# A change to a kernel

A Trainium2 kernel in raw Bass. Each change is traced through the code before it is run; then its result is given, and at the end why.

## The inputs

From the reference program:

~~~python
D_MODEL = 1024
BATCH = 1
SEQ = 512
DEPTH = 1
D_FF = 2816
FOX_HEADS = 8
FOX_HEAD_DIM = 64
FOX_WIDTH = FOX_HEADS * FOX_HEAD_DIM
Q_BLOCK = 128
GLA_HEADS = 4
GLA_DK = 64
GLA_DV = 128
GLA_KEY_WIDTH = GLA_HEADS * GLA_DK
GLA_VAL_WIDTH = GLA_HEADS * GLA_DV
GLA_GATE_RANK = 16
GLA_TAU = 16.0
GLA_CHUNK = 64
NORM_EPS = 1e-6
IN_SPLITS = [FOX_WIDTH, FOX_WIDTH, FOX_WIDTH, FOX_HEADS,
             GLA_KEY_WIDTH, GLA_KEY_WIDTH, GLA_VAL_WIDTH, GLA_GATE_RANK, GLA_VAL_WIDTH,
             D_MODEL, D_MODEL]
D_IN = sum(IN_SPLITS)
IN_OFFSETS = [sum(IN_SPLITS[:i + 1]) for i in range(len(IN_SPLITS) - 1)]
kernel_name = "hybrid_fox_gla_gated_macaron"
_drawn_inputs = setup_inputs
def setup_inputs(seed: int = 0) -> dict:
    key = jax.random.key(seed)
    ks = jax.random.split(key, 24)
    L = DEPTH
    def w(k, shape, fan_in):
        return jax.random.normal(k, shape, jnp.float32) * fan_in ** -0.5
    def gain(k, n):
        return 1.0 + 0.05 * jax.random.normal(k, (L, n), jnp.float32)
    return {
        "x": jax.random.normal(ks[0], (BATCH, SEQ, D_MODEL), jnp.float32),
        "ffn1_pre_g": gain(ks[1], D_MODEL),
        "ffn1_w_gate": w(ks[2], (L, D_MODEL, D_FF), D_MODEL),
        "ffn1_w_up": w(ks[3], (L, D_MODEL, D_FF), D_MODEL),
        "ffn1_w_down": w(ks[4], (L, D_FF, D_MODEL), D_FF),
        "ffn1_post_g": gain(ks[5], D_MODEL),
        "mix_pre_g": gain(ks[6], D_MODEL),
        "w_in": w(ks[7], (L, D_MODEL, D_IN), D_MODEL),
        "b_forget": 0.1 * jax.random.normal(ks[8], (L, FOX_HEADS), jnp.float32),
        "w_alpha_up": w(ks[9], (L, GLA_GATE_RANK, GLA_KEY_WIDTH), GLA_GATE_RANK),
        "b_alpha": 0.1 * jax.random.normal(ks[10], (L, GLA_KEY_WIDTH), jnp.float32),
        "gla_norm_g": gain(ks[11], GLA_VAL_WIDTH),
        "w_branch_fox": w(ks[12], (L, FOX_WIDTH, D_MODEL), FOX_WIDTH),
        "w_branch_gla": w(ks[13], (L, GLA_VAL_WIDTH, D_MODEL), GLA_VAL_WIDTH),
        "w_out": w(ks[14], (L, D_MODEL, D_MODEL), D_MODEL),
        "mix_post_g": gain(ks[15], D_MODEL),
        "ffn2_pre_g": gain(ks[16], D_MODEL),
        "ffn2_w_gate": w(ks[17], (L, D_MODEL, D_FF), D_MODEL),
        "ffn2_w_up": w(ks[18], (L, D_MODEL, D_FF), D_MODEL),
        "ffn2_w_down": w(ks[19], (L, D_FF, D_MODEL), D_FF),
        "ffn2_post_g": gain(ks[20], D_MODEL),
    }
def setup_inputs(seed=0):
    import zlib
    import numpy as np
    out = dict(_drawn_inputs(seed))
    spreads = {}
    factors = {'ffn2_post_g': 3.743}
    for name, (base, spread) in spreads.items():
        noise = np.random.default_rng([zlib.crc32(name.encode()), seed]).standard_normal(out[name].shape)
        drawn = base * np.exp(spread * noise) if base else spread * noise
        out[name] = __import__('jax').numpy.asarray(drawn.astype(out[name].dtype))
    for name, factor in factors.items():
        out[name] = (out[name] * factor).astype(out[name].dtype)
    return out
~~~

## The kernel

This version passes the check below. Parts that the changes do not touch are left out, as marked.

~~~python
from contextlib import ExitStack
import concourse.bass as bass
from concourse import mybir
F32 = mybir.dt.float32
F32R = mybir.dt.float32r
ACT = mybir.ActivationFunctionType
ALU = mybir.AluOpType
AX = mybir.AxisListType
P = 128
N = 512
D = 1024
FF = 2816
KD, KF, TT = D // P, FF // P, N // P
HALF = D // 2
UNIT = 1024
SLOTS = 4
EPS = 1e-6
FOX_H, FOX_D = 8, 64
GLA_H, GLA_DK, GLA_DV, CHUNK = 4, 64, 128, 64
# ... lines 20 to 28 left out
FFN_UNITS = 4 * CLASSIC + STEPS * QP + KF
U_FFN1 = 0
U_MIX = U_FFN1 + FFN_UNITS
# ... lines 32 to 35 left out
FILLERS = (("q", 1), ("gq", 0), ("gq", 1), ("gk", 0), ("gk", 1), ("k", 2), ("q", 2), ("k", 3), ("q", 3),
           ("gr", 0), ("gr", 1), ("gr", 2), ("gr", 3))
FV_BANKS, GV_BANKS = (4, 5, 6, 7), (0, 1, 2, 3)
B_Z, B_S, B_PT, B_OT, B_FILL, B_GLA = 0, (4, 5), (7, 3), 0, 6, (1, 2)
# ... lines 40 to 42 left out
TOK = N // 2
BY, BW, BX = ((4, 5), (2, 3)), (6, 7), (0, 1)
T_3, T_2, T_1, T_4 = range(4)
MASKED = -1e30
T_GV, T_GQ, T_GK, T_KST = 12, 16, 18, 20
T_OG = (T_GK, T_GQ, T_GK + 1, T_GQ + 1)
T_GR = (0, 1, 2, 3)
QS, KH, KL = (0, 1), (2, 4), (3, 5)
def slot(u):
    return u % SLOTS
def arrivals(u):
    return 16 * (u // SLOTS + 1 if u < U_MIX else CLASSIC + (u - U_MIX) // SLOTS + 1)
# ... lines 55 to 58 left out
def macaron_layer(nc, h_store, x_t, g1cols, x, w1g, w1u, w1d, g1post, gmpre, w_in, b_forget, w_alpha, b_alpha,
                  gla_g, w_bf, w_bg, w_out, gmpost, g2pre, w2g, w2u, w2d, g2post, out):
    with ExitStack() as ctx:
        def sb(name, shape, dt=F32):
            return ctx.enter_context(nc.sbuf_tensor(name, shape, dt))
        def sem(name):
            return ctx.enter_context(nc.semaphore(name))
# ... lines 66 to 68 left out
        with ExitStack() as later:
            tc = later.enter_context(nc.sbuf_tensor("tc", [P, 4, 2, KD // 2, TOK], F32R))
        a_hi = sb("a_hi", [P, SLOTS, N], F32R)
        a_lo = sb("a_lo", [P, SLOTS, N], F32R)
        og = sb("og", [P, KD, N], F32R)
        with ExitStack() as later:
            pt = later.enter_context(nc.sbuf_tensor("pt", [P, 2, TT * (TT + 1), P], F32R))
        h = sb("h", [P, TT, D])
        sb("h_rest", [P, D])
        u_hi = sb("u_hi", [P, KD, N], F32R)
# ... lines 79 to 84 stand in the diff
        of_hi, of_lo = a_hi, a_lo
        xt = arena[:, KF - KD:KF, :]
        scr = sb("scr", [P, 7 * 1024])
        silu = scr[:, 0:1024].rearrange("p (b n) -> p b n", b=2)
        scaled = scr[:, 1024:2048]
        junk = scr[:, 2048:3072]
# ... lines 91 to 95 left out
        both = scr[:, 1024:3072].rearrange("p (m f n) -> p m f n", m=2, f=2)
# ... lines 97 to 110 left out
        half_sum = scr[0:FOX_D, 5888:6400]
        pair_sum = scr[:, 6400:6912]
        fsum = scr[:, 0:N]
        w_al = scr[:, N:N + 2 * P]
        msq = scr[:, 3328:5376].rearrange("p (h n) -> p h n", h=GLA_H)
        sq_hi, sq_lo = of_hi[:, GLA_H - 1, :], of_lo[:, GLA_H - 1, :]
# ... lines 117 to 119 left out
        c_neg = sb("c_neg", [P, N], F32R)
        head_sel = sb("head_sel", [P, FOX_H, 2], F32R)
# ... lines 122 to 146 left out
        bank = ctx.enter_context(nc.psum_tensor("bank", [P, 8, HALF], F32))
# ... lines 148 to 157 left out
        hi_ready, lo_ready, unit_used = sem("hi_ready"), sem("lo_ready"), sem("unit_used")
        a_hi_ready, a_lo_ready = sem("a_hi_ready"), sem("a_lo_ready")
        silu_ready, hidden_ready = sem("silu_ready"), sem("hidden_ready")
        y_done, post_ms, post_ve, post_rstd = sem("y_done"), sem("post_ms"), sem("post_ve"), sem("post_rstd")
        y_scaled, h_new = sem("y_scaled"), sem("h_new")
        pre_ms, pre_ve, pre_rstd = sem("pre_ms"), sem("pre_ve"), sem("pre_rstd")
        normed_ready, uT_ready, uT_hi, uT_lo = sem("normed_ready"), sem("uT_ready"), sem("uT_hi"), sem("uT_lo")
        consts, const_step = sem("consts"), sem("const_step")
# ... lines 166 to 171 stand in the diff
        f_act, f_dve, c_ready, bias_set = sem("f_act"), sem("f_dve"), sem("c_ready"), sem("bias_set")
        a_act, a_dve = sem("a_act"), sem("a_dve")
        scores_ready, max_ready, exp_done = sem("scores_ready"), sem("max_ready"), sem("exp_done")
        rinv_ready, probs_ready, pt_ready, pv_done = (
            sem("rinv_ready"), sem("probs_ready"), sem("pt_ready"), sem("pv_done"))
        fox_hi, fox_lo, fox_used = sem("fox_hi"), sem("fox_lo"), sem("fox_used")
        kst_ready, kst_copied = sem("kst_ready"), sem("kst_copied")
# ... lines 179 to 196 left out
        w_sum, snap_done, quad_ready, quad_silu, quad_hidden = (
            sem("w_sum"), sem("snap_done"), sem("quad_ready"), sem("quad_silu"), sem("quad_hidden"))
        steps = [(hh, qb) for hh in range(FOX_H) for qb in range(TT)]
        NS = len(steps)
        gla_steps = [("kst", 0), ("kst", 1)]
        for j in range(2):
# ... lines 203 to 208 stand in the diff
            hh, qb = steps[s]
            first, step = (qb + 1, TT + 1) if hh % 2 == 0 else ((TT + 1) * (TT - 1 - qb), TT + 2)
            return pt[:, part, first:first + step * qb + 1:step, :]
        def pt_row(part, hh, kb):
            first = (TT + 1) * kb + kb + 1 if hh % 2 == 0 else (TT + 1) * (TT - 1 - kb)
            return pt[:, part, first:first + TT - kb, :].rearrange("p b c -> p (b c)")
        def v_psum(t):
            return bank[:, FV_BANKS[t], :].rearrange("p (h d) -> p h d", h=FOX_H)
# ... lines 217 to 222 left out
        def gain(g):
            return g.rearrange("(o n) -> o n", o=1).to_broadcast([P, D])
# ... lines 225 to 228 left out
        FILL, FILLED = {}, {}
        block_no = 0
        for sl in range(NS + 4):
            for _ in range(4 if sl < 16 else (3, 3, 2, 0)[sl % 4]):
                f, k = block_no // KD, block_no % KD
                FILL.setdefault(sl, {}).setdefault(f, []).append(k)
                if k == KD - 1:
                    FILLED[sl] = f
# ... lines 237 to 239 left out
        def fill_free(f):
# ... lines 241 to 243 left out
            kind, n = FILLERS[before]
            return {"q": (q_lo, 2 * n + 2), "k": (k_lo, 2 * n + 2), "gq": (gq_out, n + 1), "gk": (gk_out, n + 1),
                    "gr": (gr_ready, n + 1)}[kind]
# ... lines 247 to 269 left out
        def raw_down(layer, n):
            src = raw_b.rearrange("p (s n) -> p s n", s=SLOTS) if n < SLOTS else raw
# ... lines 272 to 280 left out
        def _(sp):
            def free(u, i=0):
                sp.wait_ge(lo_ready, i + (u - SLOTS + 1))
            def load(u, src, dst=None, i=0):
                free(u, i)
                dst = raw[:, slot(u), :] if dst is None else dst
                sp.dma_start(dst, src).then_inc(raw_in[slot(u)], 16)
            def tiles(u):
                return raw[:, slot(u), :].rearrange("p (k c) -> p k c", k=KD)
            def first_load(j):
                f = j // 2 * P
                sp.dma_start(tiles(j), kmajor((w1g, w1u)[j % 2], slice(f, f + P))).then_inc(raw_in[slot(j)], 16)
# ... lines 293 to 387 left out
        def _(act):
# ... lines 389 to 462 left out
            def down_hi(layer, n):
# ... lines 464 to 466 left out
                nc.scalar.activation(w_hi[:, slot(u), :], raw_down(layer, n), ACT.Copy).then_inc(hi_ready, 1)
# ... lines 468 to 472 left out
            def snapshot(layer, q, n, src):
                done = 3 * (layer * QP + q)
                act.wait_ge(unit_used, str_unit(layer, q, n + 1))
                if done:
                    act.wait_ge(quad_ready, done - 3 + n + 1)
                nc.scalar.activation(snaps[:, n, :, :], src, ACT.Copy).then_inc(snap_done, 1)
            def silu_quads(layer, q, n):
                done = 3 * (layer * QP + q)
                tile = (both[:, 0, 0, 0:TOK], both[:, 0, 1, :], both[:, 0, 0, TOK:N])[n]
                src = tile
# ... lines 483 to 486 left out
                else:
                    src = bank[:, BY[q % 2][0], 0:TOK]
                    act.wait_ge(unit_used, str_unit(layer, q, STEPS))
                    act.wait_ge(quad_hidden, done)
                nc.scalar.activation(tile, src, ACT.Silu).then_inc(quad_silu, 1)
            def t_hi(layer, n, t):
                act.wait_ge(t_whole, 4 * layer + n + 1)
                nc.scalar.activation(tc[:, t, 0, :, :], t_sum[:, t, :, :], ACT.Copy).then_inc(t_hi_ready, 1)
            def ffn(u0, layer):
                for j in range(4 * CLASSIC):
                    i, jj = j // 4, j % 4
                    if layer == 0 and j == 0:
# ... lines 499 to 501 left out
                        nc.scalar.activation(rstd_all, bank[:, 4, :], ACT.Copy).then_inc(rstd_kept, 1)
                    if jj % 2 == 0:
                        src = silu[:, jj // 2, :]
                        if layer:
                            act.wait_ge(unit_used, u0 + j + 1)
                            src = bank[:, jj, :]
                        else:
                            act.wait_ge(z_scaled, j // 2 + 1)
                        nc.scalar.activation(silu[:, jj // 2, :], src, ACT.Silu).then_inc(silu_ready, 1)
# ... lines 511 to 544 left out
            def u_pair(n):
                act.wait_ge(xt_in[n], 16)
                for k in (2 * n, 2 * n + 1):
                    nc.scalar.activation(u_hi[:, k, :], xt[:, k, :], ACT.Copy, scale=g1[:, k:k + 1]).then_inc(u0_hi, 1)
            act.wait_ge(w0_in, 16)
            nc.scalar.activation(w_hi[:, 0, 0:2 * P], raw[:, 0, 0:2 * P], ACT.Copy).then_inc(w0_hi, 1)
# ... lines 551 to 553 left out
            nc.scalar.activation(w_hi[:, 0, 2 * P:UNIT], raw[:, 0, 2 * P:UNIT], ACT.Copy).then_inc(hi_ready, 1)
# ... lines 555 to 562 left out
            ffn(U_FFN1, 0)
            boundary(1, U_MIX, small_next=True)
            def heads_rounded(kind, p, src):
                for e in range(2):
                    rows = slice(FOX_D * e, FOX_D * e + FOX_D)
                    if kind == "k":
                        nc.scalar.activation(heads_of(p, KH[e])[rows], bank[rows, src, :], ACT.Copy).then_inc(k_hi, 1)
# ... lines 570 to 581 stand in the diff
                act.wait_ge(unit_used, v + 1)
                if s == 0:
                    nc.scalar.activation(small[0:SMALL, :], bank[0:SMALL, 0, :], ACT.Identity,
                                         bias=bias_small[:, :]).then_inc(small_out, 1)
                elif v in plain:
                    heads_rounded(*FIRST[s - 1], s)
                elif v == U_FV + 3:
                    for t in range(TT):
                        nc.scalar.activation(values[:, t, :, 0, :], v_psum(t), ACT.Copy).then_inc(v_hi, 1)
                elif v == U_GV + 3:
                    for t in range(TT):
# ... lines 593 to 598 stand in the diff
                    act.wait_ge(f_act, 1)
                    nc.scalar.activation(fsum[0:FOX_H, :], fsum[0:FOX_H, :], ACT.Exp, scale=-1.0).then_inc(f_act, 1)
                    act.wait_ge(f_act, 2)
                    nc.scalar.activation(fsum[0:FOX_H, :], fsum[0:FOX_H, :], ACT.Ln, bias=1.0).then_inc(f_act, 1)
                if s in (3, 4):
                    j = s - 3
# ... lines 605 to 607 left out
                if s == 4:
# ... lines 609 to 611 left out
                    nc.scalar.activation(gb, gb, ACT.Exp, scale=-1.0).then_inc(a_act, 1)
                    act.wait_ge(a_act, 2)
                    nc.scalar.activation(gb, gb, ACT.Ln, bias=1.0).then_inc(a_act, 1)
                if s == 5:
                    act.wait_ge(a_dve, 2)
                    nc.scalar.activation(ga, gb, ACT.Exp, scale=1.0 / TAU).then_inc(a_act, 1)
                if s == 6:
                    act.wait_ge(a_dve, 3)
                    kst = arena[:, T_KST:T_KST + 2, :]
                    nc.scalar.activation(kst, kst, ACT.Exp, scale=1.0 / TAU).then_inc(a_act, 1)
                split(v + 4)
            for sl in range(SLOTS_B):
                if sl < NS:
                    hh, qb = steps[sl]
                    kend = (qb + 1) * P
# ... lines 627 to 629 left out
                    nc.scalar.activation(probs[qb], bank[:, B_S[sl % 2], 0:kend], ACT.Exp,
                                         bias=neg_max[:, sl:sl + 1],
                                         accum_out=rowsum[:, sl:sl + 1]).then_inc(exp_done, 1)
                if sl in FILLED:
                    f = FILLED[sl]
                    v = U_FILL + f
                    kind, n = FILLERS[f]
                    act.wait_ge(unit_used, v + 1)
                    if kind in "kq":
                        if n >= 2:
                            act.wait_ge(scores_ready, 8 * (n - 1))
                        heads_rounded(kind, n, fill_bank(f))
                    elif kind == "gr":
                        if n:
                            act.wait_ge(gr_ready, n)
                        nc.scalar.activation(gr_tanh, bank[:, fill_bank(f), :], ACT.Tanh, scale=0.5).then_inc(gr_e, 1)
                    elif kind == "gq":
                        nc.scalar.activation(arena[:, T_GQ + n, :], bank[:, fill_bank(f), :], ACT.Copy,
                                             scale=GLA_DK ** -0.5).then_inc(gq_out, 1)
                    else:
                        nc.scalar.activation(arena[:, T_GK + n, :], bank[:, fill_bank(f), :], ACT.Copy).then_inc(gk_out, 1)
                if 2 <= sl < NS + 2:
# ... lines 652 to 657 left out
                    nc.scalar.activation(pt_block(0, s), pt_bank(s), ACT.Copy).then_inc(pt_hi, 1)
                if sl >= 8 and sl % TT == 0:
                    hh = sl // TT - 2
                    act.wait_ge(pv_done, hh + 1)
                    if hh:
                        act.wait_ge(pair_ready, hh)
                    nc.scalar.activation(half_sum, bank[FOX_D:P, B_OT, :], ACT.Copy).then_inc(half_out, 1)
                if sl >= 13 and (sl - 13) % 8 == 0:
                    p = (sl - 13) // 8
                    act.wait_ge(pair_ready, 2 * p + 2)
                    nc.scalar.activation(of_hi[:, p, :], pair_sum, ACT.Copy).then_inc(fox_hi, 1)
                if sl == 9:
                    act.wait_ge(a_dve, 5)
                    nc.scalar.activation(ga, gb, ACT.Exp, scale=-1.0 / TAU).then_inc(a_act, 1)
                for g in gla_slots.get(sl, ()):
                    kind, n = gla_steps[g]
                    if kind == "kst":
                        act.wait_ge(kst_ready, n + 1)
                        nc.scalar.activation(kst_tok[:, 2 * n:2 * n + 2, :].rearrange("p t f -> p (t f)"),
                                             gbank(g), ACT.Copy).then_inc(kst_copied, 1)
                    if kind == "attn":
# ... lines 679 to 682 left out
                        src = gbank(g).rearrange("p (t c) -> p t c", t=TT)
                        for c in range(2):
                            rows = slice(c * CHUNK, (c + 1) * CHUNK)
                            nc.scalar.activation(intra[rows, n % 2, :, rows], src[rows, :, rows], ACT.Copy).then_inc(attn_copied, 1)
                    if kind == "o":
# ... lines 688 to 692 left out
                        nc.scalar.activation(sq_hi, msq[:, n, :], ACT.Copy).then_inc(sq_hi_out, 1)
                    if kind == "ms":
                        act.wait_ge(gms_ready, n + 1)
                        nc.scalar.activation(msq[:, n, :], gbank(g), ACT.Copy).then_inc(ms_out, 1)
                if sl < NS:
                    act.wait_ge(rinv_ready, sl + 1)
                    nc.scalar.activation(probs[qb], probs[qb], ACT.Copy,
                                         scale=rinv[:, sl:sl + 1]).then_inc(probs_ready, 1)
                if sl in FILLED:
# ... lines 702 to 707 stand in the diff
                    act.wait_ge(gla_act, 1)
                    nc.scalar.activation(msq, msq, ACT.Exp, scale=-0.5).then_inc(gla_act, 1)
            act.wait_ge(pv_done, FOX_H)
            for n in range(GLA_H):
                act.wait_ge(og_ready, n + 1)
                nc.scalar.activation(og_hi[:, n, :], arena[:, T_OG[n], :], ACT.Copy).then_inc(og_hi_ready, 1)
            def four_tiles(i, last):
                for m in range(4):
                    for j in range(3):
                        v = U_GATE + 3 * m + j
                        if j < 2:
                            act.wait_ge(unit_used, i * 12 + (v + 1))
# ... lines 720 to 727 left out
                        mm = k // 3
                        second = (second_in[mm % 2], i * 32 + 16 * (mm // 2 + 1 + (mm + 1) % 2)) if k % 3 == 2 else None
# ... lines 730 to 741 left out
        def _(dve):
# ... lines 743 to 847 left out
            def quads(layer, q, n):
                snap, dst, src = ((0, both[:, :, 0, 0:TOK], x_pair), (1, both[:, :, 1, TOK:N], y_pair(q)),
# ... lines 850 to 856 left out
            def quad_scale(q, n):
# ... lines 858 to 860 left out
                src = tile
                if n < 2:
                    dve.wait_ge(quad_ready, done + (1, 3)[n])
                else:
                    src = bank[:, BY[q % 2][0], 0:TOK]
# ... lines 866 to 902 left out
            def ffn(u0, layer):
# ... lines 904 to 906 left out
                for j in range(4 * CLASSIC):
# ... lines 908 to 912 left out
                    if jj % 2 == 0 and layer == 0:
                        dve.wait_ge(unit_used, u0 + j + 1)
# ... lines 915 to 917 left out
                    if jj % 2:
                        dve.wait_ge(unit_used, u0 + j + 1)
# ... lines 920 to 972 left out
            V.memset(c_neg[:, :].bitcast(F32), 0.0)
# ... lines 974 to 977 left out
            V.tensor_copy(head_sel[:, :, :].rearrange("p h o -> p (h o)"), arena[:, 1, 0:2 * FOX_H]).then_inc(consts, 1)
# ... lines 979 to 997 left out
                                ALU.mult).then_inc(diag_ready, 1)
                token_whole(0, t)
            split(3)
            ffn(U_FFN1, 0)
            boundary(1, U_MIX)
            def heads_rest(kind, p, src):
# ... lines 1004 to 1009 stand in the diff
                    else:
                        dve.wait_ge(q_hi, 2 * p + e + 1)
                        V.scalar_tensor_tensor(heads_of(p, QS[e])[other], bank[rows, src, :], FOX_D ** -0.5,
                                               heads_of(p, QS[e])[rows].bitcast(F32), ALU.mult, ALU.subtract).then_inc(q_lo, 1)
            for s in range(INPUT):
                v = U_MIX + s
# ... lines 1016 to 1022 left out
                if s == 1:
                    dve.wait_ge(f_act, 3)
                    V.scalar_tensor_tensor(fsum[0:FOX_H, :], small[0:FOX_H, :], 0.0, fsum[0:FOX_H, :],
                                           ALU.min, ALU.subtract).then_inc(f_dve, 1)
                    dve.wait_ge(f_dve, 1)
                    V.tensor_tensor_scan(cum[0:FOX_H, :], ones[0:FOX_H, 0:1].to_broadcast([FOX_H, N]), fsum[0:FOX_H, :],
                                         0.0, ALU.mult, ALU.add).then_inc(f_dve, 1)
                    dve.wait_ge(f_dve, 2)
                    V.tensor_scalar(c_neg[0:FOX_H, :], cum[0:FOX_H, :], -1.0, None, ALU.mult).then_inc(f_dve, 1)
                    dve.wait_ge(f_dve, 3)
                    V.scalar_tensor_tensor(c_neg[32:32 + FOX_H, :], cum[0:FOX_H, :], -1.0, c_neg[0:FOX_H, :].bitcast(F32),
                                           ALU.mult, ALU.subtract).then_inc(c_ready, 1)
                if s == 4:
# ... lines 1036 to 1038 left out
                    for j in range(2):
                        for n in range(NCH):
                            cols = slice(n * CHUNK, (n + 1) * CHUNK)
                            last = V.tensor_tensor_scan(gb[:, j, cols], ones[:, 0:1].to_broadcast([P, CHUNK]), ga[:, j, cols],
# ... lines 1043 to 1055 left out
            for sl in range(SLOTS_B):
                if sl < NS:
                    kend = (steps[sl][1] + 1) * P
                    dve.wait_ge(scores_ready, sl + 1)
# ... lines 1060 to 1064 left out
                if sl in FILLED:
                    f = FILLED[sl]
                    kind, n = FILLERS[f]
                    if kind in "kq":
                        heads_rest(kind, n, fill_bank(f))
                    elif kind == "gr":
                        dve.wait_ge(gr_e, n + 1)
                        dve.wait_ge(scores_ready, 24)
# ... lines 1073 to 1078 left out
                if sl >= 8 and sl % TT == 0:
                    hh = sl // TT - 2
                    dve.wait_ge(half_out, hh + 1)
                    if hh >= 2:
                        dve.wait_ge(fox_hi, hh // 2)
                    V.tensor_tensor(pair_sum[FOX_D * (hh % 2):FOX_D * (hh % 2) + FOX_D, :], bank[0:FOX_D, B_OT, :], half_sum,
                                    ALU.add).then_inc(pair_ready, 1)
                if sl >= 13 and (sl - 13) % 8 == 0:
                    p = (sl - 13) // 8
                    dve.wait_ge(fox_hi, p + 1)
                    V.tensor_tensor(of_lo[:, p, :], pair_sum, of_hi[:, p, :].bitcast(F32), ALU.subtract).then_inc(fox_lo, 1)
                for g in gla_slots.get(sl, ()):
                    kind, n = gla_steps[g]
# ... lines 1092 to 1122 left out
                for g in gla_slots.get(sl, ()):
                    kind, n = gla_steps[g]
# ... lines 1125 to 1171 left out
        def _(pe):
            mm = nc.tensor.matmul
# ... lines 1174 to 1182 left out
            def token_product(u, t, first, final):
                s, toks = slot(u), slice(t * P, (t + 1) * P)
# ... lines 1185 to 1211 left out
            def last_tile(u0):
                toks = slice((TT - 1) * P, TT * P)
# ... lines 1214 to 1221 left out
            def first_units(b, u0, small_first=False):
                q = TT * b
                def part(j, t0, t1, final=False):
                    toks, s = slice(t0 * P, t1 * P), slot(u0 + j)
# ... lines 1226 to 1228 left out
                    dst = bank[0:m, j, toks]
# ... lines 1230 to 1251 left out
            def product(layer, q, n, m):
                u = str_unit(layer, q, n)
                b = (BY[q % 2], BW, BY[q % 2], BX, BY[q % 2], BW, BY[q % 2])[n][m]
                dst, first = bank[:, b, 0:TOK], n in (0, 1, 3)
# ... lines 1256 to 1261 left out
            def ffn(u0, layer):
# ... lines 1263 to 1267 left out
                for j in range(4, 4 * CLASSIC):
# ... lines 1269 to 1271 left out
                    feature_product(u0 + j, bank[:, j % 4, :]).then_inc(unit_used, 1)
                for q in range(QP):
                    done = 3 * (layer * QP + q)
                    for n in range(STEPS):
# ... lines 1276 to 1293 left out
                        product(layer, q, n, 1).then_inc(unit_used, 1)
                ud, a0 = U_DOWN[layer], A_FFN[layer]
                def down(k, i=0, first=False):
# ... lines 1297 to 1304 left out
                    last.then_inc(unit_used, 1)
# ... lines 1306 to 1313 left out
            def earliest_units():
                for n in range(KD // 2):
                    ks = (2 * n, 2 * n + 1)
                    for j in range(2):
                        dst, w = bank[:, j, :], [slice(k * P, (k + 1) * P) for k in range(KD)]
# ... lines 1319 to 1332 left out
                        for k in ks:
                            last = mm(dst, w_hi[:, j, w[k]], u_lo[:, k, :], start=False, stop=k == KD - 1)
                        if n == KD // 2 - 1:
                            last.then_inc(unit_used, 1)
                weights(2)
                feature_product(2, bank[:, 2, :]).then_inc(unit_used, 1)
# ... lines 1339 to 1341 left out
                mm(bank[:, 4, :], ones[:, 0:1].to_broadcast([P, P]), rstd_diag, start=True, stop=True).then_inc(rstd_spread, 1)
                weights(3)
                feature_product(3, bank[:, 3, :]).then_inc(unit_used, 1)
            ffn(U_FFN1, 0)
            first_units(1, U_MIX, small_first=True)
            pe.wait_ge(small_out, 1)
            pe.wait_ge(w_al_in, 16)
            def decay_product(j):
                mm(bank[:, B_Z, :], w_al[ALR:ALR + RANK, j * P:(j + 1) * P], small[ALR:ALR + RANK, :],
                   start=True, stop=True).then_inc(z_ready, 1)
            decay_product(0)
            for s in range(4, INPUT):
                v = U_MIX + s
# ... lines 1355 to 1358 left out
                if v == U_GV:
                    pe.wait_ge(z_out, 2)
                    pe.wait_ge(k_lo, 4)
                    pe.wait_ge(q_lo, 2)
                first, banks = (U_FV, FV_BANKS) if v < U_GV else (U_GV, GV_BANKS)
                for kk in range(2):
                    k = 2 * (v - first) + kk
                    w = slice(kk * HALF, (kk + 1) * HALF)
                    for t in range(TT):
                        toks = slice(t * P, (t + 1) * P)
                        dst = bank[:, banks[t], :]
                        mm(dst, u_hi[:, k, toks], w_hi[:, slot(v), w], start=k == 0, stop=False)
                        mm(dst, u_hi[:, k, toks], w_lo[:, slot(v), w], start=False, stop=False)
# ... lines 1372 to 1378 stand in the diff
            for sl in range(SLOTS_B):
                if sl < NS:
                    hh, qb = steps[sl]
                    kend, toks, p, e = (qb + 1) * P, slice(qb * P, (qb + 1) * P), hh // 2, hh % 2
                    dst = bank[:, B_S[sl % 2], 0:kend]
                    if sl >= 2:
                        pe.wait_ge(exp_done, sl - 1)
# ... lines 1386 to 1394 stand in the diff
                        weights(U_FILL + f)
                        pe.wait_ge(*fill_free(f))
                    last = feature_product(U_FILL + f, bank[:, fill_bank(f), :], k_tiles)
                    if k_tiles[-1] == KD - 1:
                        last.then_inc(unit_used, 1)
                for g in gla_slots.get(sl, ()):
                    kind, n = gla_steps[g]
# ... lines 1402 to 1404 left out
                    if g in (1, 2):
                        pe.wait_ge(kst_copied, g)
                    if g == 2:
                        pe.wait_ge(a_dve, 7)
                    if g == 3:
                        pe.wait_ge(k_lo, 2 * FOX_H // 2)
# ... lines 1411 to 1413 left out
                    dst = gbank(g)
                    if kind == "kst":
                        for t in (2 * n, 2 * n + 1):
                            for j in range(2):
                                c = (t % 2) * 2 * P + j * P
                                last = nc.tensor.transpose(dst[:, c:c + P], arena[:, T_KST + j, t * P:(t + 1) * P], ident[:, :])
                        last.then_inc(kst_ready, 1)
                    if kind == "attn":
                        rows = slice(64 * (n % 2), 64 * (n % 2) + 64)
                        for t in range(TT):
                            toks = slice(t * P, (t + 1) * P)
                            last = mm(dst[:, toks], arena[rows, T_GK + n // 2, toks], arena[rows, T_GQ + n // 2, toks],
                                      start=True, stop=True)
                        last.then_inc(attn_ready, 1)
                    if kind == "kv":
                        j, part_n = n // 2, n % 2
                        pe.wait_ge(kst_copied, 2)
                        for c in range(part_n, NCH - 1, 2):
                            rows = slice(CHUNK * part_n, CHUNK * part_n + CHUNK)
                            for e in range(2):
                                hh = 2 * j + e
# ... lines 1435 to 1450 left out
                    if kind == "ms":
                        pe.wait_ge(sq_lo_out, n + 1)
                        mm(dst, mean_g[:, :], sq_hi, start=True, stop=False)
                        mm(dst, mean_g[:, :], sq_lo, start=False, stop=True).then_inc(gms_ready, 1)
                if 2 <= sl < NS + 2:
# ... lines 1456 to 1459 left out
                    hh, qb = steps[s]
# ... lines 1461 to 1465 left out
                if sl >= 7 and (sl - 7) % TT == 0:
                    hh = (sl - 7) // TT
                    pe.wait_ge(pt_lo, TT * hh + TT)
                    if hh:
                        pe.wait_ge(pair_ready, hh)
# ... lines 1471 to 1479 left out
            with pe.Fori(0, KD // 4) as i:
                for m in range(4):
                    b0, v = 4 * ((m + 1) % 2), U_GATE + 3 * m
                    pe.wait_ge(merged, i * 4 + (m + TILES - 1))
                    if m == 1:
                        pe.wait_ge(fox_lo, FOX_H // 2)
                    for j in range(2):
                        weights(v + j, i, 12)
                        feature_product(v + j, bank[:, b0 + j, :]).then_inc(unit_used, 1)
                    weights(v + 2, i, 12)
                    pe.wait_ge(fox_lo, FOX_H // 2)
                    feature_product(v + 2, bank[:, b0 + 2, :], range(4), of_hi, of_lo, 0, 3).then_inc(fox_used, 1)
                    pe.wait_ge(og_lo_ready, GLA_H)
                    feature_product(v + 2, bank[:, b0 + 3, :], range(4, 8), og_hi, og_lo, 4, 7).then_inc(unit_used, 1)
            for k in range(4):
# ... lines 1495 to 1500 left out
                last.then_inc(unit_used, 1)
# ... lines 1502 to 1505 left out
        def _(pool):
            G = nc.gpsimd
            G.memset(half_neg[:, :], -0.5).then_inc(const_step, 1)
            G.memset(ident[:, :], 0.0).then_inc(const_step, 1)
            G.memset(arena[:, 0, 0:P], 0.0).then_inc(const_step, 1)
            sel = arena[:, 1, 0:2 * FOX_H]
            G.memset(sel, 0.0).then_inc(const_step, 1)
            pool.wait_ge(const_step, 4)
            G.affine_select(out=ident[:, :], in_=ident[:, :], compare_op=ALU.not_equal, fill=1.0, base=0,
                            pattern=[[-1, P]], channel_multiplier=1).then_inc(const_step, 1)
            G.affine_select(out=arena[:, 0, 0:P], in_=arena[:, 0, 0:P], compare_op=ALU.is_ge, fill=MASKED, base=0,
                            pattern=[[-1, P]], channel_multiplier=1).then_inc(const_step, 1)
            selv = sel.rearrange("p (h o) -> p h o", o=2)
            for n in range(2):
                if n:
                    pool.wait_ge(const_step, 6 + n)
                G.affine_select(out=selv, in_=selv, compare_op=ALU.not_equal, fill=1.0, base=-32 * n,
                                pattern=[[-1, FOX_H], [0, 2]], channel_multiplier=1).then_inc(const_step, 1)
            def power(n, ve, rstd, stepped, ready):
                c = slice(n, n + 1)
                pool.wait_ge(stepped, n + 1)
                G.tensor_tensor(rstd[:, c], ve[:, c], half_neg[:, :], ALU.pow).then_inc(ready, 1)
            def pre(n):
                c = slice(n, n + 1)
                pool.wait_ge(pre_ms, n + 1)
                G.tensor_scalar(ve_pre[:, c], ms_pre[:, c], EPS, None, ALU.add).then_inc(pre_ve, 1)
                power(n, ve_pre, rstd_pre, pre_ve, pre_rstd)
            def post(n, half):
                c = slice(n, n + 1)
                pool.wait_ge(post_ms, n + 1)
                if n < TT:
                    pool.wait_ge(eps_set, 1)
                    G.tensor_tensor(ve_post[:, c], ms_post[:, c], eps_pre[:, c], ALU.add).then_inc(post_ve, 1)
                else:
                    G.tensor_scalar(ve_post[:, c], ms_post[:, c], 4 * EPS if half else EPS, None, ALU.add).then_inc(post_ve, 1)
# ... lines 1541 to 1544 left out
                    pre(TT * (b + 1) + t)
            for t in range(TT):
                pre(t)
            pool.wait_ge(pre_ve, TT)
            G.tensor_scalar(eps_pre[:, :], ve_pre[:, 0:TT], 4 * EPS, None, ALU.mult).then_inc(eps_set, 1)
            pool.wait_ge(t_whole, 4)
            G.dma_start(g_post, gain(g1post)).then_inc(g_post_in, 16)
# ... lines 1552 to 1559 stand in the diff
                    rows = slice(c * CHUNK, (c + 1) * CHUNK)
                    blk = intra[rows, n % 2, :, rows]
                    G.affine_select(out=blk, in_=blk, compare_op=ALU.is_ge, fill=0.0, base=0,
                                    pattern=[[0, TT], [1, CHUNK]], channel_multiplier=-1).then_inc(attn_masked, 1)
            pool.wait_ge(og_lo_ready, GLA_H)
            pool.wait_ge(fox_lo, FOX_H // 2)
            G.dma_start(g_pre, gain(g2pre)).then_inc(g_pre_in, 16)
            G.dma_start(g_post, gain(gmpost)).then_inc(g_post_in, 16)
            between(1, False)
            pool.wait_ge(y_scaled, 2 * TT)
            G.dma_start(g_post, gain(g2post)).then_inc(g_post_in, 16)
# ... lines 1571 to 1573 left out
            G.tensor_scalar(ve_half[:, 0:1], ms_half[:, 0:1], 4 * EPS, None, ALU.add).then_inc(half_ve, 1)
            pool.wait_ge(half_ms, 2)
            pool.wait_ge(half_ve, 1)
            G.tensor_tensor(ve_half[:, 1:2], ve_half[:, 0:1], ms_half[:, 1:2], ALU.add).then_inc(half_ve, 1)
            pool.wait_ge(half_ve, 2)
            n = 3 * TT - 1
            G.tensor_tensor(rstd_post[:, n:n + 1], ve_half[:, 1:2], half_neg[:, :], ALU.pow).then_inc(post_rstd, 1)
# ... lines 1581 to 1583 left out
def kernel(**inputs):
# ... lines 1585 to 1591 left out
    for name, a in (("in_x_t", np.ascontiguousarray(x.T)), ("in_g1_cols", np.ascontiguousarray(g1.reshape(KD, P).T))):
        arrays[name] = a
        args.append(nc.dram_tensor(name, a.shape, mybir.dt.from_np(a.dtype), kind="ExternalInput").ap())
    for name in _INS:
        a = np.ascontiguousarray(inputs[name])[0]
        arrays[f"in_{name}"] = a
        args.append(nc.dram_tensor(f"in_{name}", a.shape, mybir.dt.from_np(a.dtype), kind="ExternalInput").ap())
# ... lines 1599 to 1603 left out
~~~

## The check

Each version is built for the chip and then run in the instruction-level simulator with its race detector on. The run must end, and the outputs must be finite and agree with the reference within bounds. A version can fail by a data race, a semaphore race, a deadlock, NaN or inf, wrong values, a read of memory that it has not written, or a refusal by the build. The simulator fills memory that was never written with NaN and refuses most reads of bytes that still belong to an earlier tile.

## Change 1, to the kernel above

~~~diff
--- before.py
+++ after.py
@@ -79,6 +79,8 @@
         u_lo = sb("u_lo", [P, KD, N], F32R)
         with ExitStack() as later:
             qk = later.enter_context(nc.sbuf_tensor("qk", [P, 2, 6, N], F32R))
+            later.enter_context(nc.sbuf_tensor("qk_rest", [P, T_KST - 12, N], F32))
+            q_last = later.enter_context(nc.sbuf_tensor("q_last", [P, 2, N], F32R))
         arena = sb("arena", [P, KF, N])
         og_hi, og_lo = og[:, 0:GLA_H, :], og[:, GLA_H:KD, :]
         values = og[:, :, :].rearrange("p a n -> p (a n)").rearrange("p (k h b d) -> p k h b d", k=TT, h=FOX_H, b=2)
@@ -166,6 +168,9 @@
         small_out, k_hi, k_lo, q_hi, q_lo = sem("small_out"), sem("k_hi"), sem("k_lo"), sem("q_hi"), sem("q_lo")
         v_hi, v_lo, gv_out = sem("v_hi"), sem("v_lo"), sem("gv_out")
         k_spread = [sem(f"k_spread{p}") for p in range(FOX_H // 2)]
+        c_spread = [sem(f"c_spread{p}") for p in range(FOX_H // 2)]
+        q_spread = [sem(f"q_spread{p}") for p in range(FOX_H // 2)]
+        keys_padded, queries_padded = sem("keys_padded"), sem("queries_padded")
         gq_out, gk_out, h_kept, h_back = sem("gq_out"), sem("gk_out"), sem("h_kept"), sem("h_back")
         pt_hi, pt_lo, half_out, pair_ready = sem("pt_hi"), sem("pt_lo"), sem("half_out"), sem("pair_ready")
         z_ready, z_out = sem("z_ready"), sem("z_out")
@@ -203,6 +208,8 @@
             gla_steps += [("attn", 2 * j), ("attn", 2 * j + 1), ("kv", 2 * j), ("kv", 2 * j + 1),
                           ("o", 2 * j), ("ms", 2 * j), ("o", 2 * j + 1), ("ms", 2 * j + 1)]
         cum = scr[:, 2048:2560]
+        def second_query(p, e):
+            return (of_hi, of_lo)[e][:, p, :] if p < 3 else q_last[:, e, :]
         def heads_of(p, tile):
             return qk[:, p % 2, tile, :]
         def pt_block(part, s):
@@ -570,12 +577,19 @@
                     else:
                         nc.scalar.activation(heads_of(p, QS[e])[rows], bank[rows, src, :], ACT.Copy,
                                              scale=FOX_D ** -0.5).then_inc(q_hi, 1)
+            def second_queries(p):
+                act.wait_ge(q_hi, 2 * p + 2)
+                act.wait_ge(queries_padded, 2 * p + 2)
+                for e in range(2):
+                    rows = slice(FOX_D * e, FOX_D * e + FOX_D)
+                    act.dma_start(second_query(p, e)[rows].bitcast(F32),
+                                  heads_of(p, QS[e])[rows].bitcast(F32)).then_inc(q_spread[p], 16)
             def spread_keys(p):
-                act.wait_ge(k_lo, 2 * p + 2)
+                act.wait_ge(k_hi, 2 * p + 2)
                 for e in range(2):
                     rows, other = slice(FOX_D * e, FOX_D * e + FOX_D), slice(FOX_D * (1 - e), FOX_D * (1 - e) + FOX_D)
-                    act.dma_start(qk[other, p % 2, KH[e]:KL[e] + 1, :].bitcast(F32),
-                                  qk[rows, p % 2, KH[e]:KL[e] + 1, :].bitcast(F32)).then_inc(k_spread[p], 16)
+                    act.dma_start(qk[other, p % 2, KH[e], :].bitcast(F32),
+                                  qk[rows, p % 2, KH[e], :].bitcast(F32)).then_inc(k_spread[p], 16)
             act.wait_ge(const_in, 16 * len(consts_dma))
             for s in range(INPUT):
                 v = U_MIX + s
@@ -593,6 +607,8 @@
                         nc.scalar.activation(arena[:, T_GV + t, :], bank[:, GV_BANKS[t], :], ACT.Copy).then_inc(gv_out, 1)
                 if s in (4, 6):
                     spread_keys((s - 4) // 2)
+                if s == 5:
+                    second_queries(0)
                 if s == 1:
                     act.wait_ge(small_out, 1)
                     nc.scalar.activation(fsum[0:FOX_H, :], small[0:FOX_H, :], ACT.Abs).then_inc(f_act, 1)
@@ -702,6 +718,8 @@
                     split(v + 4, second=(second_in[0], 32) if v + 4 == U_GATE + 2 else None)
                 if sl - 1 in FILLED and FILLERS[FILLED[sl - 1]][0] == "k":
                     spread_keys(FILLERS[FILLED[sl - 1]][1])
+                if sl - 1 in FILLED and FILLERS[FILLED[sl - 1]][0] == "q":
+                    second_queries(FILLERS[FILLED[sl - 1]][1])
                 if sl == NS + 4:
                     act.wait_ge(ms_out, GLA_H)
                     nc.scalar.activation(msq, msq, ACT.Ln, scale=4.0, bias=eps_t[:, :]).then_inc(gla_act, 1)
@@ -1004,6 +1022,7 @@
                 for e in range(2):
                     rows, other = slice(FOX_D * e, FOX_D * e + FOX_D), slice(FOX_D * (1 - e), FOX_D * (1 - e) + FOX_D)
                     if kind == "k":
+                        dve.wait_ge(keys_padded, 4)
                         dve.wait_ge(k_hi, 2 * p + e + 1)
                         V.tensor_tensor(heads_of(p, KL[e])[rows], bank[rows, src, :], heads_of(p, KH[e])[rows].bitcast(F32),
                                         ALU.subtract).then_inc(k_lo, 1)
@@ -1372,7 +1391,6 @@
                         last = mm(dst, u_lo[:, k, toks], w_hi[:, slot(v), w], start=False, stop=k == KD - 1)
                 last.then_inc(unit_used, 1)
             pe.wait_ge(v_lo, TT)
-            pe.wait_ge(c_ready, 1)
             read = {"kst": lambda n: (kst_copied, n + 1), "attn": lambda n: (attn_copied, 2 * n + 2),
                     "kv": lambda n: (state_ready, (NCH - 1) * (n // 2 + 1)), "o": lambda n: (on_ready, n + 1),
                     "ms": lambda n: (ms_out, n + 1)}
@@ -1386,9 +1404,11 @@
                     if e == 0 and qb == 0:
                         pe.wait_ge(q_lo, 2 * p + 2)
                         pe.wait_ge(k_spread[p], 32)
+                        pe.wait_ge(k_lo, 2 * p + 2)
+                        pe.wait_ge(c_spread[p], 32)
+                        pe.wait_ge(q_spread[p], 32)
                     mm(dst, heads_of(p, QS[e])[:, toks], heads_of(p, KH[e])[:, 0:kend], start=True, stop=False)
-                    mm(dst, heads_of(p, QS[e])[:, toks], heads_of(p, KL[e])[:, 0:kend], start=False, stop=False)
-                    mm(dst, head_sel[:, hh, 0:1].to_broadcast([P, P]), c_neg[:, 0:kend], start=False, stop=False)
+                    mm(dst, second_query(p, e)[:, toks], heads_of(p, KL[e])[:, 0:kend], start=False, stop=False)
                     mm(dst[:, qb * P:kend], ident_r[:, :], causal[:, :], start=False, stop=True).then_inc(scores_ready, 1)
                 for f, k_tiles in FILL.get(sl, {}).items():
                     if k_tiles[0] == 0:
@@ -1552,8 +1572,32 @@
             pool.wait_ge(quad_hidden, 3 * QP)
             G.dma_start(g_pre, gain(gmpre)).then_inc(g_pre_in, 16)
             between(0, True)
+            def pad_query(p):
+                for e in range(2):
+                    G.memset(second_query(p, e).bitcast(F32), 1.0).then_inc(queries_padded, 1)
+            def spread_gates(p):
+                for e in range(2):
+                    row, hh = FOX_D * (1 - e), 2 * p + e
+                    G.dma_start(qk[row:row + 2, p % 2, KL[e], :].bitcast(F32),
+                                c_neg[hh:hh + 33:32, :].bitcast(F32)).then_inc(c_spread[p], 16)
+            pool.wait_ge(unit_used, U_MIX)
+            for b in range(2):
+                for e in range(2):
+                    G.memset(qk[:, b, KL[e], :].bitcast(F32), 0.0).then_inc(keys_padded, 1)
+            for p in range(3):
+                pad_query(p)
             pool.wait_ge(c_ready, 1)
+            pool.wait_ge(keys_padded, 4)
+            spread_gates(0)
+            spread_gates(1)
             G.memset(scr[:, 1280:2304], 0.0).then_inc(intra_zeroed, 1)
+            pool.wait_ge(scores_ready, 8)
+            spread_gates(2)
+            pool.wait_ge(kst_copied, 2)
+            pad_query(3)
+            pool.wait_ge(scores_ready, 16)
+            spread_gates(3)
+            pool.wait_ge(queries_padded, FOX_H)
             for n in range(GLA_H):
                 pool.wait_ge(attn_copied, 2 * n + 2)
                 for c in range(2):
~~~

### Trace

1. The diff, hunk by hunk.
   - Allocation: `qk_rest` ([P, 8, N]) and `q_last` ([P, 2, N]) follow `qk` in the stack that closes before `arena`.
   - Semaphores: four `c_spread`, four `q_spread`, `keys_padded`, `queries_padded`.
   - `second_query(p, e)`: `of_hi`/`of_lo` tile p for p<3, `q_last[:, e]` for p=3.
   - Act: new `second_queries`; `spread_keys` waits `k_hi` and moves only `KH`.
   - Act calls: `second_queries(0)` at s=5, the others one slot after a q filler.
   - DVE: `keys_padded` ≥ 4 before the `KL` write.
   - PE: drops the `c_ready` wait; waits `k_lo`, `c_spread`, `q_spread`; the `head_sel` matmul goes, and the `KL` matmul takes `second_query`.
   - Pool: memsets of `KL` and query tiles, gate DMAs from `c_neg`, new waits before the mask loop.

2. Addresses. One tile is 512·4 = 2048 B. `qk` takes 12, `qk_rest` 20−12 = 8, `q_last` 2, together 22 = KF, exactly `arena`. So `q_last` is arena tiles 20 and 21, which are `T_KST` and `T_KST + 1`, and there is no growth. `of_hi`, `of_lo` are `a_hi`, `a_lo` with four tiles each. Tile 3 is `sq_hi`/`sq_lo`, which explains the special case for p=3.

3. Arithmetic for e=0. The `KL[0]` tile holds k_lo in rows 0..63, c_neg rows hh and hh+32 in rows 64 and 65, zeros in 66..127. `second_query` holds q_hi in rows 0..63 and 1.0 in 64..127. The product is q_hi·k_lo + c_hi + c_lo. For e=1 the gate rows are 0 and 1, the key rows 64..127, hh = 2p+1. The old form also had q_lo·k_lo, a product of two rounding rests, far below the leading terms. The gates keep both parts. Contents of `c_neg` were written as F32R and are copied bitwise; 1.0 and 0.0 are exact.

4. Operand legality. `c_neg[hh:hh+33:32]` for hh=7 is rows 7 and 39, inside 128. The step lies in dim 0 and the last dim is contiguous; the Trainium skill's DMA page faults partition steps in later dims, not this one. Source and destination are both [2, 512] and both are cast to F32, so no dtype cast occurs. Each pool memset targets SBUF. The second matmul has K=128 on both sides.

5. First contents of `KL`. Pool: `pool.wait_ge(unit_used, U_MIX)`, then four memsets. Could these tiles still hold FFN1 hidden values someone reads? Units 0..U_MIX−1 are finished by PE at that count, and PE consumes a hidden tile only after the a_hi/a_lo splits. None of the uses printed for the boundary is in `arena`. Views defined in left-out lines cannot be checked. DVE's k_lo write waits `keys_padded` 4, so the whole-tile memset cannot erase k_lo. Does Pool reach it? `between(0, True)` serves norms that precede the mixer, and none of the printed waits up to the key memsets needs a mixer unit. That closes.

6. Query pads 0..2 overwrite a_hi/a_lo tiles 0..2. PE's last FFN1 readings are covered by the same `unit_used` wait. `tc` aliases that memory too (a_hi 8 KiB + a_lo 8 KiB + og 16 KiB = 32 KiB), but its products precede the down units. After the pad, Act waits `queries_padded` 2p+2: 2, 4, 6, 8 for p = 0..3, matching Pool's order with two increments per p.

7. Are second queries read before of_hi/of_lo is overwritten? p=0 serves steps 0..7, and `of_hi[:, 0]` is written at sl=13 after `pair_ready` 2, which follows head 1's PV product on PE, issued after its score products. PE matmuls complete in program order per the Trainium skill's TensorE page. p=1 serves steps 8..15 against sl=21; p=2 serves 16..23 against sl=29. `of_lo` follows `fox_hi`. p=3 never touches of_hi. Closed.

8. `q_last` against `T_KST`. `pool.wait_ge(kst_copied, 2)` means both transposes were copied out, so PE has read tiles 20 and 21. The exp at s=6 precedes the transposes. A left-out DVE line that also reads them later is not excluded, but printed uses of `T_KST` end there. `T_OG` uses 16..19 and `T_GR` 0..3, disjoint from 20, 21.

9. Double-buffered `qk`. `spread_gates(2)` writes buffer 0 after `scores_ready` 8, that is after steps 0..7; `spread_gates(3)` writes buffer 1 after 16. DVE's k_lo write for p=2 goes to the other partition half, so it cannot meet the DMA. Its own WAR is held by `k_hi`, which Act raises after `scores_ready` 8. Zeros in the remaining pad rows survive, since `spread_keys` no longer writes `KL`.

10. DMA sources. `spread_keys` reads only `KH[rows]`, finished at `k_hi` 2p+2, so leaving `k_lo` is sound; PE now waits `k_lo` 2p+2 itself. `second_queries` reads q_hi rows after `q_hi` 2p+2, while DVE writes q_lo in the other half. Reuse of QS and KH for p+2 follows `scores_ready`, and PE waited both full DMA counts, 32, first. Each pair has its own semaphore, so no partial completions of two pairs mix.

11. Removal of `pe.wait_ge(c_ready, 1)`. PE reads neither `c_neg` nor `head_sel` here any more. Pool waits `c_ready` 1, whose producer waited `f_dve` 3, so both c_neg rows are written. PE waits `c_spread[p]` 32.

12. Deadlock, the main question: Pool now waits `scores_ready` 16 before masking. Could PE wait for a mask before slot 15? Fillers take 8 blocks, four per slot, so filler f ends at slot 2f+1: k2 at 11, q2 at 13, k3 (f=7) at 15. PE at g=3 waits `k_lo` 8, which needs k3, so g=3 sits in slot 15 or later, where step 15's scores are issued before the GLA steps. The first "o" is g=6. `scores_ready` 16 therefore never depends on a mask.

13. Other waits on that chain. `kst_copied` 2 comes from g=1, and PE itself requires it at g=2. q3 is f=8 with 3+3+2 blocks in slots 16..18, so Act calls `second_queries(3)` at slot 19 and needs `queries_padded` 8, hence Act's own copy at g=1 in an earlier position. The slot table is left out; g=1 comes two steps before g=3, and 18 steps must end by the last slots, so a place after 19 would be odd. PE at sl=16 needs `c_spread[2]` (after 8) and `q_spread[2]` (Act sl=14, pads 6). At sl=24 it needs `c_spread[3]` (after 16). All precede. At s=5 Act needs pads 2, which Pool makes before even `c_ready`. `intra_zeroed` comes before `scores_ready` 8 on Pool. No cycle appears.

14. Pool cores: the gate DMA waits `keys_padded` 4, so the memsets have landed. The `pool.wait_ge(queries_padded, FOX_H)` is met by Pool's own eight memsets.

15. Weighing. No fault was met. The riskiest access is the reuse of tiles 20 and 21 as `q_last`, closed by `pool.wait_ge(kst_copied, 2)`; next is the delayed masking, closed by PE's `k_lo` wait at g=3. The remaining doubt is in left-out slot tables and aliases. The forecast is a pass.

Verdict before the run: it passes the check (chance of passing: 83 in 100).

### Result

The version passed the check. It also gave the right result on a Trainium2 chip.

## Why change 1 passed

A near version failed with a data race:

~~~text
PsumBankConflict: PSUM bank conflict (core 0): DVE READ(bank) and the earlier Activation READ(bank) both use PSUM bank 2, partitions 0-31, and nothing orders them: the earlier instruction is Activation instruction #223 and engine DVE is only synchronized with Activation instructions through #221.
Prior Instruction I-1046 : ACT Activation wait:S[queries_padded]>=2 out=[dt.float32r@a_hi_set:[[2048, 64], [1, 512]]] in=[dt.float32@bank_set+1024:[[4096, 64], [1, 512]], 0, 0.125, 0] func=ActivationFunctionType.Copy  update:S[q_again]++1
[cut]
~~~

From that version to this one (the hunks that bear on the fault; one other is left out):

~~~diff
--- before.py
+++ after.py
@@ -170,5 +170,6 @@
         k_spread = [sem(f"k_spread{p}") for p in range(FOX_H // 2)]
         c_spread = [sem(f"c_spread{p}") for p in range(FOX_H // 2)]
-        keys_padded, queries_padded, q_again = sem("keys_padded"), sem("queries_padded"), sem("q_again")
+        q_spread = [sem(f"q_spread{p}") for p in range(FOX_H // 2)]
+        keys_padded, queries_padded = sem("keys_padded"), sem("queries_padded")
         gq_out, gk_out, h_kept, h_back = sem("gq_out"), sem("gk_out"), sem("h_kept"), sem("h_back")
         pt_hi, pt_lo, half_out, pair_ready = sem("pt_hi"), sem("pt_lo"), sem("half_out"), sem("pair_ready")
@@ -577,10 +578,11 @@
                         nc.scalar.activation(heads_of(p, QS[e])[rows], bank[rows, src, :], ACT.Copy,
                                              scale=FOX_D ** -0.5).then_inc(q_hi, 1)
-                if kind == "q":
-                    act.wait_ge(queries_padded, 2 * p + 2)
-                    for e in range(2):
-                        rows = slice(FOX_D * e, FOX_D * e + FOX_D)
-                        nc.scalar.activation(second_query(p, e)[rows], bank[rows, src, :], ACT.Copy,
-                                             scale=FOX_D ** -0.5).then_inc(q_again, 1)
+            def second_queries(p):
+                act.wait_ge(q_hi, 2 * p + 2)
+                act.wait_ge(queries_padded, 2 * p + 2)
+                for e in range(2):
+                    rows = slice(FOX_D * e, FOX_D * e + FOX_D)
+                    act.dma_start(second_query(p, e)[rows].bitcast(F32),
+                                  heads_of(p, QS[e])[rows].bitcast(F32)).then_inc(q_spread[p], 16)
             def spread_keys(p):
                 act.wait_ge(k_hi, 2 * p + 2)
@@ -606,4 +608,6 @@
                 if s in (4, 6):
                     spread_keys((s - 4) // 2)
+                if s == 5:
+                    second_queries(0)
                 if s == 1:
                     act.wait_ge(small_out, 1)
@@ -715,4 +719,6 @@
                 if sl - 1 in FILLED and FILLERS[FILLED[sl - 1]][0] == "k":
                     spread_keys(FILLERS[FILLED[sl - 1]][1])
+                if sl - 1 in FILLED and FILLERS[FILLED[sl - 1]][0] == "q":
+                    second_queries(FILLERS[FILLED[sl - 1]][1])
                 if sl == NS + 4:
                     act.wait_ge(ms_out, GLA_H)
@@ -1401,5 +1407,5 @@
                         pe.wait_ge(k_lo, 2 * p + 2)
                         pe.wait_ge(c_spread[p], 32)
-                        pe.wait_ge(q_again, 2 * p + 2)
+                        pe.wait_ge(q_spread[p], 32)
                     mm(dst, heads_of(p, QS[e])[:, toks], heads_of(p, KH[e])[:, 0:kend], start=True, stop=False)
                     mm(dst, second_query(p, e)[:, toks], heads_of(p, KL[e])[:, 0:kend], start=False, stop=False)
~~~

The easiest place to break was the second copy of the high query. Its natural source is the PSUM bank that Act has just read for `q_hi`, but DVE reads that same bank for `q_lo`. DVE starts after `dve.wait_ge(q_hi, 2 * p + e + 1)`, so an Act read of the bank issued after those increments, with no wait that leads back from DVE's read to Act, is unordered with it.

The near version did this: two more `nc.scalar.activation(second_query(p, e)[rows], bank[rows, src, :], ...)`. Its message names Activation #223, which writes `a_hi` from `bank_set+1024` (bank 2) with scale 0.125, while DVE is synchronized only through #221. The numbering fits #221 as the first `q_hi` copy. The printed part of the message does not name the DVE instruction; it is likely the `scalar_tensor_tensor` for `q_lo` of pair 0. The rule, that two engines may not be unordered on one bank and partitions, reads included, comes from the message, and the Trainium skill's PSUM page agrees.

Here `act.dma_start(second_query(p, e)[rows]..., heads_of(p, QS[e])[rows]...)` reads SBUF, so Act's last read of each half of the bank's partitions precedes the `q_hi` increment that DVE waits on for that half. `act.wait_ge(q_hi, 2 * p + 2)` makes the source complete, DVE writes only the other half, and `pe.wait_ge(q_spread[p], 32)` holds both the use and, through `scores_ready`, the source's reuse. The simulator run and the chip run both passed.

The trace in hindsight. The forecast was right. Step 10 comes nearest to the deciding point: the source rows are finished at `q_hi` 2p+2, DVE writes the other half, and each pair has its own semaphore with a full count of 32. It never says that taking the copy from SBUF spares a second Act read of the bank beside DVE's, which is the near version's fault. Step 15 ranked the `q_last` reuse highest instead. Recounted and holding: 12+8+2 = 22 tiles, fillers ending at slots 11, 13, 15 and 18, eight pads, 18 GLA steps. Steps 5, 8 and 13 leaned on left-out aliases, DVE lines and the slot table; the pass settles that the build and simulator find no cycle or race there.

To carry over. When a change needs a second copy of a PSUM result that another engine reads after the first copy's increment, check that the added read is ordered with that engine's read of the bank, or that it comes from SBUF, with its completion count awaited before use.
